# A change to a kernel

A Trainium2 kernel in raw Bass. Each change is traced through the code before it is run; then its result is given, and at the end why.

## The inputs

From the reference program:

~~~python
D_MODEL = 1024
BATCH = 1
SEQ = 512
DEPTH = 1
N_META = 16
CHUNK = 128
PAD_FRONT = CHUNK - N_META
D_MIX = D_MODEL
RET_HEADS = 4
RET_DK = D_MIX // 2 // RET_HEADS
RET_DV = D_MIX // 2 // RET_HEADS
MLSTM_HEADS = 4
MLSTM_DH = D_MIX // 2 // MLSTM_HEADS
CONV_K = 5
N_EXPERTS = 16
EC_CAPACITY = 2
D_FF = 128 * ((8 * D_MODEL // 3 + 127) // 128)
ROPE_BASE = 10000.0
EPS = 1e-6
NEG = -1e30
RET_QK = RET_HEADS * RET_DK
RET_V = RET_HEADS * RET_DV
ML_W = MLSTM_HEADS * MLSTM_DH
N_GATES = 4 * MLSTM_HEADS
PROJ_SIZES = (RET_QK, RET_QK, RET_V, RET_V, ML_W, ML_W, ML_W, ML_W, N_GATES)
PROJ_COLS = sum(PROJ_SIZES)
SPLIT_AT = tuple(int(s) for s in np.cumsum(PROJ_SIZES)[:-1])
N_MEM = 256
SSD_D_INNER = D_MODEL
SSD_HEAD_DIM = 64
SSD_HEADS = SSD_D_INNER // SSD_HEAD_DIM
SSD_GROUPS = 4
SSD_HEADS_PER_GROUP = SSD_HEADS // SSD_GROUPS
SSD_STATE = 128
SSD_CONV = 4
SSD_CHUNK = 128
SSD_CONV_DIM = SSD_D_INNER + 2 * SSD_GROUPS * SSD_STATE
DIL_HEADS_PER_GROUP = 4
def setup_inputs(seed=0):
    out = dict(first_inputs(seed))
    for name, value in second_inputs(seed + 1).items():
        if name != "x":
            out[name + "_2"] = value
    return out
def setup_inputs(seed=0):
    import zlib
    import numpy as np
    out = dict(_drawn_inputs(seed))
    spreads = {}
    factors = {'conv_b': 3.337,
     'dil_q_norm_w_2': 6.268,
     'dil_k_norm_w_2': 6.015,
     'mem_norm_w_2': 5.351,
     'mem_q_norm_w_2': 7.268,
     'mem_k_norm_w_2': 5.875,
     'ssd_conv_b_2': 8.0,
     'ssd_d_2': 8.0,
     'ssd_norm_w_2': 5.457,
     'norm_ffn_w_2': 3.942}
    for name, (base, spread) in spreads.items():
        noise = np.random.default_rng([zlib.crc32(name.encode()), seed]).standard_normal(out[name].shape)
        drawn = base * np.exp(spread * noise) if base else spread * noise
        out[name] = jnp.asarray(drawn.astype(out[name].dtype))
    for name, factor in factors.items():
        out[name] = (out[name] * factor).astype(out[name].dtype)
    return out
~~~

## The kernel

This version passes the check below. Parts that the changes do not touch are left out, as marked.

~~~python
from contextlib import ExitStack, contextmanager
import concourse.bass as bass
from concourse import mybir
ALU = mybir.AluOpType
ACT = mybir.ActivationFunctionType
F32 = mybir.dt.float32
I32 = mybir.dt.int32
U32 = mybir.dt.uint32
F32R = mybir.dt.float32r
AX_X = mybir.AxisListType.X
P = 128
D = 1024
KD = D // P
SEQ = 512
META = 16
TOK = SEQ + META
# ... lines 17 to 19 left out
NT = SEQ // P
# ... lines 21 to 29 left out
REL_W = REL_BASE + TOK
# ... lines 31 to 41 left out
class Stage:
# ... lines 43 to 49 left out
    def sb(self, name, shape, dt=F32, side="left"):
        return self.stack.enter_context(self.nc.sbuf_tensor(f"{self.name}_{name}", shape, dt, side=side,
                                                            align_bytes=MATMUL_ALIGN if dt == F32R else 32))
    def ps(self, name, shape, dt=F32):
        return self.stack.enter_context(self.nc.psum_tensor(f"{self.name}_{name}", shape, dt))
    def sem(self, name):
        return self.nc.alloc_semaphore(f"{self.name}_{name}")
# ... lines 57 to 61 left out
    before = nc.snapshot_sems()
# ... lines 63 to 66 left out
        self.eng, self.sem, self.n = eng, sem, 0
# ... lines 68 to 75 left out
def load(nc, name, pairs):
    with Stage(nc, name) as st:
        landed = st.sem("landed")
# ... lines 79 to 84 left out
def normalise(nc, name, x, tiles, gain_col, ident, xT, gain_row=None, kept=None, feed=None, prime=False, loads=(), late_loads=(),
# ... lines 86 to 88 left out
    with Stage(nc, name) as st:
# ... lines 90 to 100 left out
        dve_order, loaded, late_in, side_in = (st.sem(s) for s in ("dve_order", "loaded", "late_in", "side_in"))
# ... lines 102 to 268 left out
        self.col, self.rows, self.parts, self.tokens, self.after = col, rows, parts, tokens, after
# ... lines 270 to 284 left out
def project(nc, name, chunks, wide=256, k_max=KD):
# ... lines 286 to 293 left out
    with Stage(nc, name) as st:
        raw = st.sb("raw", [P, 2, k_max, wide])
# ... lines 296 to 370 left out
SIDES = 3
class Feed:
    def __init__(self, nc, st, name, chunks, banks=3, wide=256, k_max=KD, pause=(), lead=0, side=(NT, 256),
# ... lines 374 to 376 left out
        self.first, self.last = {}, {}
# ... lines 378 to 399 left out
        if ring is None:
            ring = (st.sb(name + "_raw", [P, 2, k_max, wide]), st.sb(name + "_high", [P, 2, k_max, wide], F32R),
                    st.sb(name + "_low", [P, 2, k_max, wide], F32R))
        self.raw, self.high, self.low = ring
# ... lines 404 to 445 left out
        kp, nk, cols = self.chunks[c][0].shape
# ... lines 447 to 460 left out
    def sp(self, sp, r=0, rounds=1):
        for t in self.share("sp", r, rounds):
            n = self.job_at.get(t - self.lag - 1, -1)
            if n in self.stores:
                eng, count = self.place[n]
                sp.wait_ge(self.taken[eng], count)
                sp.dma_start(self.jobs[n][1].store, self.staged(n)).then_inc(self.stored[self.stores[n] % 4], 16)
            for c in range(self.loads()):
                if t == (0 if c < 2 else self.split_tick(c - 2)) and c not in self.loaded:
                    if c >= 2:
                        sp.wait_ge(self.low_done, c - 1)
                    owner, at = self.chunk(c)
                    sp.dma_start(owner.slot_of(owner.raw, at), owner.chunks[at][0]).then_inc(owner.raw_in[at % 2], 16)
            for k, c in enumerate(self.sides):
                before = self.last[self.sides[k - SIDES]] if k >= SIDES else None
                if t == (0 if before is None else self.when[before] + self.lag + 1):
                    if before is not None:
                        self.wait_for(sp, before)
                    sp.dma_start(self.side[:, k % SIDES, :, :], self.chunks[c][3]
                                 ).then_inc(self.side_in[k % SIDES], 16)
        if self.at["sp"] == self.ticks and r == rounds - 1 and self.kept is None:
            self.all_stored(sp)
# ... lines 483 to 520 left out
    def take_out(self, engine, which, n):
# ... lines 522 to 525 left out
        if n in self.stores:
# ... lines 527 to 529 left out
            ins = job.emit(self.nc, self.view(n), self.staged(n))
        elif c in self.sides:
            k = self.sides.index(c)
            engine.wait_ge(self.side_in[k % SIDES], 16 * (k // SIDES + 1))
            ins = job.emit(self.nc, self.view(n), self.side[:, k % SIDES, :, :])
        else:
            ins = job.emit(self.nc, self.view(n))
# ... lines 537 to 601 left out
    def load(self, name, pairs, ticks, before=None):
        landed = self.nc.alloc_semaphore(name + "_landed")
# ... lines 604 to 611 left out
def split_of(st, name, shape, side="left"):
# ... lines 613 to 650 left out
def retention(nc, io, rqk, rv, rg, y, feed, rg_last, h_pairs, h_back):
# ... lines 652 to 657 left out
    with Stage(nc, "ret") as st:
# ... lines 659 to 663 left out
        diag = st.sb("diag", [P, REL_W])
        arg = st.sb("arg", [P, REL_W])
# ... lines 666 to 676 left out
        landed, trig_in, rot_half, rotated, abs_done, soft_done, arg_done = (
            st.sem(s) for s in ("landed", "trig_in", "rot_half", "rotated", "abs_done", "soft_done", "arg_done"))
        exp_done, decay_ready, scored, weighted_ready, key_mixed, mix_out = (
            st.sem(s) for s in ("exp_done", "decay_ready", "scored", "weighted_ready", "key_mixed", "mix_out"))
        var_ready, root_ready, dve_order, act_order = (
# ... lines 682 to 871 left out
def mlstm_gates(nc, io, cols, gates16, gates, ident, g_col, exp_col, scratch, feed):
    with Stage(nc, "mlg") as st:
# ... lines 874 to 880 left out
        moved, abs_done, soft_done, rows_done, turn_done, copied, stored, dve_order, act_order = (
# ... lines 882 to 960 left out
def mlstm(nc, io, qk, v1, mo, y, g_col, exp_col, max_dram, feed, mo_last):
# ... lines 962 to 966 left out
    ring = 4
    W = P + 1
    with Stage(nc, "mls") as st:
        raw = st.sb("raw", [P, n_t, TOK])
        arg = st.sb("arg", [P, 3, TOK])
        weight = st.sb("weight", [P, 2, n_t, TOK])
        max_rows = st.sb("max_rows", [P, ring, TOK])
        keep = st.sb("keep", [P, 2, P])
# ... lines 975 to 981 left out
        landed, scored, raw_ready, arg_ready, exp_ready, weight_ready, mix_done, mix_out = (
            st.sem(s) for s in ("landed", "scored", "raw_ready", "arg_ready", "exp_ready", "weight_ready",
                                "mix_done", "mix_out"))
        var_ready, root_ready, gn_in, dve_order = (
# ... lines 986 to 993 left out
        with nc.Block() as block:
# ... lines 995 to 1044 left out
            def _(dve):
# ... lines 1046 to 1048 left out
                def exponents(p, n):
                    h, d = passes[p]
                    i, rows, col = order_of[n]
                    m = p * n_t + n
                    lo, hi = span(d, col, rows)
                    if m >= 3:
                        dve.wait_ge(weight_ready, m - 2)
                    if n == 0:
                        dve.wait_ge(max_in[p // 2 % 2], 32 * (p // 4 + 1))
                    dve.tensor_scalar(arg[:rows, m % 3, lo:hi], max_rows[:rows, p % ring, lo:hi],
                                      g_col[:rows, i, d * HEADS + h:d * HEADS + h + 1], 0.0,
                                      ALU.subtract, ALU.max).then_inc(arg_ready, 1)
# ... lines 1061 to 1168 left out
def turn_rows(nc, name, x, tiles, ident, xT, k_tiles=KD, feed=None):
# ... lines 1170 to 1217 left out
def route(nc, io, h, h_dram, u, u_dram, router_p, ident, slot_gate, slot_tok, ring):
    n_t = len(ALL_TILES)
    with Stage(nc, "route") as st:
# ... lines 1221 to 1228 left out
        small = st.ps("small", [P, 512])
# ... lines 1230 to 1234 left out
        dve_order = st.sem("dve_order")
        with nc.Block() as block:
# ... lines 1237 to 1270 left out
            def _(dve):
                order = InOrder(dve, dve_order)
                dve.tensor_copy(by_expert[:, 0:SEQ], router_p[:EXPERTS, 0:SEQ]).then_inc(taken, 1)
                dve.tensor_copy(by_expert[:, SEQ:SEQ + META], router_p[:EXPERTS, SEQ:SEQ + META]).then_inc(taken, 1)
# ... lines 1275 to 1279 left out
                dve.tensor_tensor(logits[:, :, :], logits[:, :, :],
                                  top1[:, :].unsqueeze(2).broadcast_to([P, n_t, EXPERTS]),
                                  ALU.subtract).then_inc(shifted, 1)
# ... lines 1283 to 1303 left out
            def _(act):
                act.wait_ge(shifted, 1)
                act.activation(logits[:, :, :], logits[:, :, :], ACT.Exp).then_inc(exp_done, 1)
                for q in range(FF_RING):
                    act.wait_ge(ring.raw_in[q], 16)
                    for half in range(2):
                        act.copy(ring.half_of(ring.high, q, half), ring.half_of(ring.raw, q, half)
                                 ).then_inc(ring.high_done, 1)
# ... lines 1312 to 1319 left out
class ExpertRing:
# ... lines 1321 to 1326 left out
        self.raw = st.sb("expert_raw", [P, FF_RING, KD * FF_CHUNK])
# ... lines 1328 to 1347 left out
    def load(self, sp, e, q):
# ... lines 1349 to 1351 left out
        sp.dma_start(self.slot_of(self.raw, q)[:, 0:KD * width], src).then_inc(self.raw_in[q % FF_RING], 16)
# ... lines 1353 to 1359 left out
def expert_ffn(nc, io, u_dram, slot_gate, slot_tok, ident, h_dram, ring):
# ... lines 1361 to 1363 left out
    block_of, half_of, raw, high, low, raw_in, high_done, low_done = (
        ring.block_of, ring.half_of, ring.raw, ring.high, ring.low, ring.raw_in, ring.high_done, ring.low_done)
    with Stage(nc, "ffn") as st:
# ... lines 1367 to 1412 left out
        with nc.Block() as block:
# ... lines 1414 to 1524 left out
            def _(act):
# ... lines 1526 to 1531 left out
                def expert(e, first=False):
                    for q in range(FF_NB):
                        if q >= FF_RING or not first:
                            act.wait_ge(block_used, e * FF_NB + q + 1)
                            act.wait_ge(raw_in[q % FF_RING], (e * per_slot + q // FF_RING) * 16 + 16)
                            for h in range(2):
                                act.copy(half_of(high, q, h), half_of(raw, q, h)).then_inc(high_done, 1)
# ... lines 1539 to 1565 left out
            def _(dve):
# ... lines 1567 to 1574 left out
                def expert(e, first=False):
                    for q in range(FF_NB):
                        for h in range(2 if q >= FF_AHEAD or not first else 0):
                            dve.wait_ge(high_done, (e * FF_NB + q) * 2 + h + 1)
                            ring.make_low(dve, q, h).then_inc(low_done, 1)
# ... lines 1580 to 1597 left out
                def take_x(e, a):
                    dve.wait_ge(x_high_done, 2 * e + a + 1)
                    dve.tensor_tensor(x_part(x_low, a), x_turned_part(), x_part(x_high, a).bitcast(F32),
                                      ALU.subtract).then_inc(x_low_done, 1)
# ... lines 1602 to 1607 left out
def first_block(nc, io, h, h_dram, ident, dbg=None):
# ... lines 1609 to 1613 left out
    with Stage(nc, "b1") as st:
        cols = st.sb("cols", [P, COLS_1_N])
# ... lines 1616 to 1622 left out
        with Stage(nc, "mix") as mx:
# ... lines 1624 to 1641 left out
            def convolved(t):
                def taps(nc):
# ... lines 1644 to 1648 left out
                    for j in range(CONV_K):
                        tap = cols[:, w0 + t * CONV_K + j:w0 + t * CONV_K + j + 1]
                        moved = late["padded"][:, t % 2, j:j + TOK]
                        if j == 0:
                            ins = nc.vector.tensor_scalar(out, moved, tap, cols[:, b0 + t:b0 + t + 1],
                                                          ALU.mult, ALU.add)
                        else:
                            nc.vector.wait_ge(conv_step, (CONV_K - 1) * t + j)
                            ins = nc.vector.scalar_tensor_tensor(out, moved, tap, out, ALU.mult, ALU.add)
                        ins.then_inc(conv_step if j < CONV_K - 1 else conv_done, 1)
# ... lines 1659 to 1752 left out
        with Stage(nc, "moe") as s1:
            ring = ExpertRing(io, s1)
# ... lines 1755 to 1772 left out
SSD_HEADS = 16
SSD_HD = D // SSD_HEADS
SSD_GROUPS = 4
SSD_RATIO = SSD_HEADS // SSD_GROUPS
# ... lines 1777 to 1787 left out
ROT_HALF = ROT // 2
# ... lines 1789 to 1804 left out
def rms_groups(nc, name, xs, groups, width, gain, feed=None):
    n = len(xs)
    with Stage(nc, name) as st:
        squares = st.sb("squares", [P, 2, groups * width])
        ssq = st.sb("ssq", [P, n, groups])
        squared, summed, inverted, rooted, dve_order = (
            st.sem(s) for s in ("squared", "summed", "inverted", "rooted", "dve_order"))
        def grouped(ap):
            return ap.rearrange("p (g w) -> p g w", g=groups)
        with nc.Block() as block:
            @block.scalar
            def _(act):
                for i in range(n):
                    if i >= 2:
                        act.wait_ge(summed, i - 1)
                    act.activation(squares[:, i % 2, :], xs[i], ACT.Square).then_inc(squared, 1)
# ... lines 1821 to 1859 left out
def memory_path(nc, feed, ticks, ident, mem, mem_gain, mem_uT, mkv, mq, y_ssd, ssdS, mqT, mkT, q_gain, k_gain, loads, x_reload):
# ... lines 1861 to 1868 left out
    with Stage(nc, "mpath") as st:
# ... lines 1870 to 1883 left out
        dve_order = st.sem("dve_order")
# ... lines 1885 to 1890 left out
        with nc.Block() as block:
            @block.sync
            def _(sp):
# ... lines 1894 to 1900 left out
                dst, at, landed = x_reload
                sp.dma_start(dst, at).then_inc(landed, 16)
# ... lines 1903 to 1993 left out
            def _(dve):
                order = InOrder(dve, dve_order)
                def ssd_rows(i):
                    dve.wait_ge(ssd_high, i + 1)
                    dve.tensor_tensor(ssdS[1][:, :, cols(i)], turned_of(i, KD), ssdS[0][:, :, cols(i)].bitcast(F32),
                                      ALU.subtract).then_inc(slot_free, 1)
# ... lines 2000 to 2008 left out
                def mem_rows(i):
                    dve.wait_ge(mem_high, i + 1)
                    dve.tensor_tensor(mem_uT[1][:, :, cols(i)], gained[i], mem_uT[0][:, :, cols(i)].bitcast(F32),
                                      ALU.subtract).then_inc(mem_low, 1)
# ... lines 2013 to 2059 left out
                inverted(k_ssq, k_summed, n_mem, k_inverted)
                feed.dve(dve, 16, ticks)
                dve.wait_ge(k_rooted, 1)
                for i in range(n_mem):
                    norm(mkv[:, i, 0:MEM_W], k_ssq[:, i, :], k_gain, k_normed)
                feed.dve(dve, 17, ticks)
                for i in range(n_mem):
                    take_turned(first_k + i, mkT[:, :, cols(i)])
# ... lines 2068 to 2074 stand in the diff
        acum = st.sb("acum", [SSD_HEADS, SEQ])
        ones = st.sb("ones", [SSD_HEADS, SEQ])
        a = st.sb("a", [SSD_HEADS, 1])
        dt_col = st.sb("dt_col", [P, NT, SSD_HEADS])
        small = st.ps("small", [P, NT, 2, SSD_HEADS])
        turned = st.ps("turned", [P, 2, D])
# ... lines 2081 to 2086 stand in the diff
            def _(dve):
                order = InOrder(dve, dve_order)
                order(dve.memset(ones[:, :], 1.0))
                order(dve.tensor_scalar(dt_raw[:, :], dt_raw[:, :], cols[:SSD_HEADS, bias:bias + 1], None, ALU.add))
                dve.scalar_tensor_tensor(soft[:, :], dt_raw[:, :], -1.0, dt_raw[:, :], ALU.mult,
                                         ALU.max).then_inc(abs_done, 1)
                dve.wait_ge(soft_done, 1)
                order(dve.scalar_tensor_tensor(dt[:, :], dt_raw[:, :], 0.0, soft[:, :], ALU.max, ALU.add))
                dve.wait_ge(a_done, 1)
                order(dve.tensor_scalar(soft[:, :], dt[:, :], a[:, :], -1.0, ALU.mult, ALU.mult))
# ... lines 2097 to 2103 stand in the diff
                    dve.wait_ge(x_turned, i + 1)
                    order(dve.tensor_copy(xs[:, i, :], turned[:, i % 2, :]))
                    dve.sem_inc(x_out, 1)
                    order(dve.tensor_tensor(
                        x_dt[:, i, :].rearrange("p (h e) -> p h e", h=SSD_HEADS),
                        xs[:, i, :].rearrange("p (h e) -> p h e", h=SSD_HEADS),
                        dt_col[:, i, :].unsqueeze(2).broadcast_to([P, SSD_HEADS, SSD_HD]), ALU.mult))
                    feed.dve(dve, i, NT)
            @block.scalar
            def _(act):
                order = InOrder(act, act_order)
                act.activation(a[:, :], cols[:SSD_HEADS, a_log:a_log + 1], ACT.Exp).then_inc(a_done, 1)
                act.wait_ge(abs_done, 1)
                order(act.activation(soft[:, :], soft[:, :], ACT.Exp, scale=-1.0))
                act.activation(soft[:, :], soft[:, :], ACT.Ln, bias=1.0).then_inc(soft_done, 1)
# ... lines 2119 to 2123 left out
            def _(pe):
                def turn_x(i):
                    if i >= 2:
                        pe.wait_ge(x_out, i - 1)
                    for k in range(KD):
                        last = pe.transpose(turned[:, i % 2, k * P:(k + 1) * P], xbc[:, k, i * P:(i + 1) * P],
# ... lines 2130 to 2135 left out
                pe.wait_ge(rows_done, 1)
                for i in range(NT):
                    pe.transpose(small[:, i, 0, :], acum[:, i * P:(i + 1) * P], ident[:SSD_HEADS, :SSD_HEADS])
                    last = pe.transpose(small[:, i, 1, :], dt[:, i * P:(i + 1) * P], ident[:SSD_HEADS, :SSD_HEADS])
                last.then_inc(cols_turned, 1)
                feed.pe(pe, 2, 4)
                turn_x(2)
                feed.pe(pe, 3, 4)
# ... lines 2144 to 2186 stand in the diff
            @block.scalar
            def _(act):
                for p in range(SSD_HEADS):
                    g = p // SSD_RATIO
                    if p % SSD_RATIO == 0:
                        if p:
                            act.wait_ge(weight_ready, NT * p)
                        for n in range(NT):
# ... lines 2195 to 2225 stand in the diff
                    dve.scalar_tensor_tensor(y[:, :, part], y[:, :, part], skip[:, p:p + 1],
# ... lines 2227 to 2242 stand in the diff
                    feed.dve(dve, p, SSD_HEADS)
                take_out(SSD_HEADS - 1)
                dve.wait_ge(mix_out, SSD_HEADS)
                feed.wait_for(dve, z_end - 1)
                for i in range(NT):
                    order(dve.tensor_tensor(y[:, i, :], y[:, i, :], z[:, i, :], ALU.mult))
            @block.tensor
            def _(pe):
                def score(g):
                    for n in range(NT):
                        m = g * NT + n
                        if m >= 2:
                            pe.wait_ge(raw_ready, m - 1)
                        pe.matmul(scores[:, m % 2, n * P:], xbc[:, KD + g, n * P:(n + 1) * P],
                                  xbc[:, KD + SSD_GROUPS + g, n * P:SEQ], start=True, stop=True
                                  ).then_inc(scored, 1)
                def mix(p):
                    pe.wait_ge(weight_ready, NT * (p + 1))
                    if p >= 2:
                        pe.wait_ge(mix_out, p - 1)
                    for i in range(NT):
                        for n in range(i + 1):
                            last = pe.matmul(mixed[:, p % 2, i * SSD_HD:(i + 1) * SSD_HD], weight[:, p % 2, n, i * P:(i + 1) * P],
                                             x_dt[:, n, p * SSD_HD:(p + 1) * SSD_HD], start=(n == 0), stop=(n == i))
                        last.then_inc(mix_done, 1)
                score(0)
                for p in range(SSD_HEADS):
                    feed.pe(pe, p, SSD_HEADS)
                    if p % SSD_RATIO == SSD_RATIO - 1 and p + 1 < SSD_HEADS:
                        score(p // SSD_RATIO + 1)
                    mix(p)
def rope(nc, io, qk, feed):
# ... lines 2275 to 2278 left out
    with Stage(nc, "rope") as st:
# ... lines 2280 to 2284 left out
        rest = st.sb("rest", [P, 2, NT, ROT_HALF])
        a, b, c, d = (st.sb(s, [P, heads, ROT_HALF]) for s in "abcd")
        landed, reduced, sines, dve_order = (st.sem(s) for s in ("landed", "reduced", "sines", "dve_order"))
        with nc.Block() as block:
            @block.sync
            def _(sp):
                sp.dma_start(pos_i[:, :], io["positions"]).then_inc(landed, 16)
                sp.dma_start(inv[:, :], io["c_inv"].partition_broadcast(P)).then_inc(landed, 16)
                feed.sp(sp)
                sp.wait_ge(landed, 32)
            @block.vector
            def _(dve):
                order = InOrder(dve, dve_order)
                dve.wait_ge(landed, 32)
# ... lines 2299 to 2326 left out
            def _(act):
                feed.act(act, 0, 4)
                act.wait_ge(reduced, 1)
                act.activation(rest[:, :, :, :], rest[:, :, :, :], ACT.Sin).then_inc(sines, 1)
# ... lines 2331 to 2337 left out
def attend(nc, name, units, ident, groups, wide, scale, s, pT, feed):
    n_u = len(units)
    rounds = n_u + 2
    with Stage(nc, name) as st:
# ... lines 2342 to 2346 left out
        scored, masked, peaked, exped, turn_done, turn_out, mix_done, mix_out, dve_order = (
            st.sem(x) for x in ("scored", "masked", "peaked", "exped", "turn_done", "turn_out", "mix_done",
                                "mix_out", "dve_order"))
        with nc.Block() as block:
            @block.tensor
            def _(pe):
                def score(u):
# ... lines 2354 to 2359 left out
                    last.then_inc(scored, 1)
# ... lines 2361 to 2371 left out
                def mix(u):
                    _, w, _, values, out = units[u]
                    pe.wait_ge(turn_out, (u + 1) * groups)
                    if u:
                        pe.wait_ge(mix_out, u)
# ... lines 2377 to 2380 left out
                    last.then_inc(mix_done, 1)
# ... lines 2382 to 2390 left out
            def _(dve):
                order = InOrder(dve, dve_order)
                for u in range(rounds):
                    if u < n_u:
                        _, w, mask, _, _ = units[u]
                        dve.wait_ge(scored, u + 1)
# ... lines 2397 to 2407 left out
                    if u >= 2:
                        v, out = u - 2, units[u - 2][4]
                        dve.wait_ge(mix_done, v + 1)
                        order(dve.reciprocal(total[:, v % 4:v % 4 + 1], total[:, v % 4:v % 4 + 1]))
                        dve.tensor_scalar(out, mixed[:, 0:out.shape[1]], total[:, v % 4:v % 4 + 1], None,
                                          ALU.mult).then_inc(mix_out, 1)
                    feed.dve(dve, u, rounds)
            @block.scalar
            def _(act):
                for u in range(rounds):
                    if 1 <= u <= n_u:
                        v, w = u - 1, units[u - 1][1]
                        if v >= 2:
                            act.wait_ge(mix_done, v - 1)
# ... lines 2422 to 2425 left out
                    if u < n_u:
                        w = units[u][1]
                        act.wait_ge(peaked, u + 1)
                        if u >= 4:
                            act.wait_ge(mix_out, u - 3)
# ... lines 2431 to 2456 left out
def query_scores(nc, io, x, hn, hnT, ident, v, ix, late, table):
    hc = 2 * PEER_HEADS
    ring = 3
    now = hc - LATE
    w_q = io["peer_w_query_2"][0].rearrange("(k p) c -> p k c", p=P)
    with Stage(nc, "query") as st:
# ... lines 2463 to 2466 left out
        scored, sc_taken = (st.sem(s) for s in ("scored", "sc_taken"))
        dve_order = InOrder(nc.vector, st.sem("best_order"))
        def job(c):
            def emit(nc, ps):
                if c >= ring:
                    nc.scalar.wait_ge(scored, c - ring + 1)
                return nc.scalar.copy(qT[:, c % ring, :], ps)
            def score(nc):
# ... lines 2475 to 2479 left out
                last.then_inc(scored, 1)
            def take(nc):
                nc.scalar.wait_ge(scored, c + 1)
# ... lines 2483 to 2491 left out
        feed = Feed(nc, st, "proj_query", [(w_q[:, :, n * 256:(n + 1) * 256], hnT, [job(2 * n), job(2 * n + 1)])
                                           for n in range(PEER_HEADS)], banks=2, lead=1, dve_first=True)
# ... lines 2494 to 2498 left out
        feed.run(last=table.first_loads)
# ... lines 2500 to 2524 left out
    last = SEL_PIECES - 1
# ... lines 2526 to 2529 left out
    before = {"dot": ("finish", 0), "coef": ("dot", PEER_SLOTS - 1), "acc": ("coef", 0)}
# ... lines 2531 to 2572 left out
        self.raw = st.sb("table_raw", [P, PR_RAW, 2 * D])
# ... lines 2574 to 2580 left out
class Selection:
    def __init__(self, nc, io, st, found, late, match, cand):
# ... lines 2583 to 2598 left out
        self.selected, self.top_ready, self.exp_ready, self.finished = (
            st.sem(x) for x in ("selected", "top_ready", "exp_ready", "finished"))
        self.order = InOrder(self.dve, st.sem("sel_order"))
# ... lines 2602 to 2607 left out
        H, T, order, dve = PEER_HEADS, PEER_TOP, self.order, self.dve
# ... lines 2609 to 2651 left out
    def finish(self, i, turned):
        H, T, order, dve = PEER_HEADS, PEER_TOP, self.order, self.dve
        dve.wait_ge(self.exp_ready, i + 1)
# ... lines 2655 to 2663 left out
def peer_experts(nc, io, hn, hnT, h, ident, found, late, table, a_dram, g_dram, h_dram, out):
# ... lines 2665 to 2675 left out
    with Stage(nc, "peer") as st:
        raw, raw_in = table.raw, table.raw_in
# ... lines 2678 to 2700 left out
        high_done, low_done, scored, summed, gelu_done = (
            st.sem(x) for x in ("high_done", "low_done", "scored", "summed", "gelu_done"))
# ... lines 2703 to 2735 left out
        def used(engine, q):
            if q < PAIRS:
                engine.wait_ge(scored, 2 * (q + 1))
            else:
                engine.wait_ge(summed, q - PAIRS + 1)
        with nc.Block() as block:
            @block.sync
            def _(sp):
                sp.dma_start(select.iota[:, :], io["c_iota128"].partition_broadcast(P)).then_inc(select.iota_in, 16)
# ... lines 2745 to 2831 left out
            def _(pe):
# ... lines 2833 to 2849 left out
                for q in range(PAIRS):
# ... lines 2851 to 2853 left out
                    for j in range(2):
# ... lines 2855 to 2872 left out
                        last.then_inc(scored, 1)
# ... lines 2874 to 2897 left out
            def _(act):
                for q in range(PEER_BLOCKS + 2):
                    if q < PEER_BLOCKS:
# ... lines 2901 to 2903 left out
                        for half in range(2):
                            cols = slice(half * D, (half + 1) * D)
                            act.copy(high[:, q % 2, cols], raw[:, q % PR_RAW, cols]).then_inc(high_done, 1)
                    b = q - 2
                    if 0 <= b < PAIRS:
                        for j in range(2):
                            tile = 2 * b + j
                            act.wait_ge(scored, tile + 1)
# ... lines 2912 to 2915 left out
                    for task in (plan[q - 1] if 1 <= q <= PEER_BLOCKS else ()):
# ... lines 2917 to 2931 left out
                        elif task[0] == "sel" and task[2] == last_piece:
                            i = task[1]
                            act.wait_ge(select.top_ready, i + 1)
                            act.activation(select.top[:, i % 2, :, :], select.top[:, i % 2, :, :], ACT.Exp
                                           ).then_inc(select.exp_ready, 1)
# ... lines 2937 to 2939 left out
                    for task in (plan[q] if q < PAIRS else ()):
                        if task[0] == "g":
# ... lines 2942 to 2953 left out
                            for t in range(G_TOK):
                                col = task[2] * G_TOK + t
                                act.wait_ge(distance, n * G_TOK + t + 1)
                                act.activation(onehot[:, n % AB_RING, 1, t, :], onehot[:, n % AB_RING, 1, t, :],
                                               ACT.Relu, scale=turned[:, i, 3, col:col + 1],
                                               bias=turned[:, i, 2, col:col + 1]).then_inc(gated, 1)
                    b = q - PAIRS
                    if 0 <= b < PAIRS:
                        act.wait_ge(product_done, b + 1)
                        if b == 0:
                            act.wait_ge(scored, 2 * PAIRS)
                        act.copy(c_high[:, b % 2, :, :], a_tile[:, b % 2, :, :]).then_inc(c_high_done, 1)
            @block.vector
            def _(dve):
                accumulated = 0
                for q in range(PEER_BLOCKS):
# ... lines 2970 to 2972 left out
                    if 0 <= b < PAIRS:
                        dve.wait_ge(c_high_done, b + 1)
                        dve.tensor_tensor(c_low[:, b % 2, :, :], a_tile[:, b % 2, :, :],
                                          c_high[:, b % 2, :, :].bitcast(F32), ALU.subtract).then_inc(c_low_done, 1)
# ... lines 2977 to 3026 left out
def final_norms(nc, io, h_dram, x, others, ident, uT, feed):
    with Stage(nc, "fin") as st:
# ... lines 3029 to 3036 left out
        others_in, cleared, dve_order = (st.sem(s) for s in ("others_in", "cleared", "dve_order"))
# ... lines 3038 to 3044 left out
        with nc.Block() as block:
            @block.sync
            def _(sp):
                sp.dma_start(x[:, 0, :], h_dram[META:META + P, :]).then_inc(x_in[0], 16)
                sp.dma_start(gains[:, 0, :], io["final_g_row"].partition_broadcast(P)).then_inc(gain_in[0], 16)
# ... lines 3050 to 3079 left out
            def _(dve):
                order = InOrder(dve, dve_order)
                dve.memset(ssq[:, :, :], 1.0).then_inc(cleared, 1)
                for s in range(NT + 2):
# ... lines 3084 to 3099 left out
                    if s >= 2:
                        dve.wait_ge(high_done, s - 1)
                        dve.tensor_tensor(part(uT[1], s - 2), turned_of(s - 2), part(uT[0], s - 2).bitcast(F32),
                                          ALU.subtract).then_inc(low_done, 1)
# ... lines 3104 to 3118 left out
def second_block(nc, io, x, h_dram, ident, out, dbg=None):
# ... lines 3120 to 3123 left out
    acum_dram = nc.dram_tensor("scratch_acum", [SSD_HEADS, SEQ], F32).ap()
# ... lines 3125 to 3127 left out
    with Stage(nc, "b2") as st:
        cols = st.sb("cols", [P, COLS_2_N])
# ... lines 3130 to 3132 left out
        with Stage(nc, "branches") as br:
            normed = Stage(nc, "normed")
            uT = split_of(normed, "uT", [P, KD, SEQ], side="right")
            ring = (br.sb("proj_raw", [P, 2, KD, 256]), br.sb("proj_high", [P, 2, KD, 256], F32R),
# ... lines 3137 to 3157 left out
            def split_merged(t):
                def take_high(nc):
                    nc.scalar.copy(source["merged"][0][:, t, :], merged[:, t, :]).then_inc(merged_high, 1)
                def take_low(nc):
                    nc.vector.wait_ge(merged_high, t + 1)
                    nc.vector.tensor_tensor(source["merged"][1][:, t, :], merged[:, t, :],
                                            source["merged"][0][:, t, :].bitcast(F32), ALU.subtract
# ... lines 3165 to 3179 left out
            def added(n, i, rows, col):
                cols = slice(n * 256, (n + 1) * 256)
# ... lines 3182 to 3197 left out
            merge_feed = Feed(nc, br, "proj_br", branch(1, "w_dil_br_2", lambda: dilS, True) + [
                (w_kv[:, :, n * 256:(n + 1) * 256], lambda: mem_uT, mkv_jobs(n)) for n in range(2 * MEM_W // 256)] +
                branch(0, "w_ssd_br_2", lambda: ssdS) + branch(2, "w_mem_br_2", lambda: source["mem"], last=True) + [
                (w_o[:, :, n * 256:(n + 1) * 256], whole_merged, [added(n, *t) for t in SEQ_TILES])
                for n in range(D // 256)], pause=[mem_end], side=(2, SEQ), ring=ring, primed=True, offset=1)
            gate_feed.primes(merge_feed)
            qkv_staging = normed.sb("qkv_staging", [P, 4, 256], side="right")
            branch_sems = nc.snapshot_sems()
            with Stage(nc, "ssdbuf") as s1:
                y = x[:, 0:NT, :]
# ... lines 3208 to 3214 stand in the diff
                def convolved(t):
                    def emit(nc, ps):
                        a = acc[:, t % 2, :]
                        if t >= 2:
                            nc.vector.wait_ge(silu_done, t - 1)
                        done = SSD_CONV * t
                        for back in range(SSD_CONV):
                            j = SSD_CONV - 1 - back
                            tap = cols[:, w0 + t * SSD_CONV + j:w0 + t * SSD_CONV + j + 1]
                            if back == 0:
                                ins = nc.vector.tensor_scalar(a, ps, tap, cols[:, b0 + t:b0 + t + 1],
                                                              ALU.mult, ALU.add)
                            else:
                                nc.vector.wait_ge(conv_done, done + back - t)
                                ins = nc.vector.scalar_tensor_tensor(a[:, back:SEQ], ps[:, 0:SEQ - back], tap,
                                                                     a[:, back:SEQ], ALU.mult, ALU.add)
                            if j:
                                ins.then_inc(conv_done, 1)
                        return ins
                    def second(nc):
                        nc.scalar.activation(xbc[:, t, :], acc[:, t % 2, :], ACT.Silu).then_inc(silu_done, 1)
# ... lines 3236 to 3245 left out
                chunks.append((w_cols(OFF_DT, SSD_HEADS), uT, [
                    Job("channel", 0, SSD_HEADS, lambda nc, ps: nc.vector.tensor_copy(dt_raw[:, :], ps), "dve")]))
                chunks += [(w_cols(n * 256, 256), uT, turned_z(n)) for n in range(D // 256)]
                chunks += [(w_cols(OFF_DQ + n * 256, 256), uT, kept_qkv(n)) for n in range(3 * DIL_W // 256)]
                ssd_feed = feed = Feed(nc, s1, "proj_ssd", chunks, lead=1, dve_first=True, ring=ring, kept=qkv_staging)
                feed.primes(gate_feed)
                n_xbc = XBC_TILES + 1
                z_end = n_xbc + NT * (D // 256)
                def store_x(sp):
                    sp.dma_start(x_dram, x[:, 0:NT, :]).then_inc(x_stored, 16)
                feed.allot(1)
                final_norms(nc, io, h_dram, x, [(cols[:, :], io["p_cols_2"])], ident, uT, feed)
                feed.run_to(n_xbc + feed.lag + 1, store_x)
# ... lines 3259 to 3267 stand in the diff
                rms_groups(nc, "ssd_norm", [y[:, i, :] for i in range(NT)], SSD_GROUPS, D // SSD_GROUPS,
                           gain_row[:, :], feed)
                feed.run()
                if dbg: dbg("y_ssd", y[:, :, :])
                y_ssd = y
            mq = br.sb("mq", [P, NT, MEM_W])
            dilS = split_of(br, "dilS", [P, dil_k, SEQ])
            with Stage(nc, "dilbuf") as s1:
                qkv = s1.sb("qkv", [P, NT, 3 * DIL_W])
                y = x[:, NT, :].rearrange("p (i c) -> p i c", i=NT)
                q_gain = s1.sb("q_gain", [P, DIL_HD])
                k_gain = s1.sb("k_gain", [P, DIL_HD])
                mask = s1.sb("mask", [P, len(DIL), SEQ])
                feed = gate_feed
                feed.attach(s1)
                feed.load("load_dil", [(qkv[:, :, :], qkv_dram.rearrange("i p c -> p i c")),
                                       (q_gain[:, :], io["dil_q_row"].partition_broadcast(P)),
                                       (k_gain[:, :], io["dil_k_row"].partition_broadcast(P)),
# ... lines 3286 to 3291 left out
                qkT = s1.sb("qkT", [P, 2 * DIL_W // P, SEQ])
# ... lines 3293 to 3297 left out
                for i in range(NT):
                    w = (i + 1) * P
                    for j in range(DIL_J):
# ... lines 3301 to 3306 left out
                        units.append((pieces, w, mask[:, :, SEQ - w:SEQ],
# ... lines 3308 to 3318 left out
            with own_semaphores(nc), Stage(nc, "merge") as s1:
# ... lines 3320 to 3325 left out
                gated, merged_high, merged_low = (s1.sem(s) for s in ("gated", "merged_high", "merged_low"))
                x_back = s1.sem("x_back")
# ... lines 3328 to 3377 left out
        ident = st.sb("ident", [P, P])
# ... lines 3379 to 3454 left out
    arrays, io = {}, {}
    for name, a in {**constants(), **layouts({k: np.asarray(v) for k, v in inputs.items()})}.items():
        arrays[f"in_{name}"] = np.ascontiguousarray(a)
        io[name] = nc.dram_tensor(f"in_{name}", a.shape, mybir.dt.from_np(a.dtype), kind="ExternalInput").ap()
# ... lines 3459 to 3462 left out
~~~

## The check

Each version is built for the chip and then run in the instruction-level simulator with its race detector on. The run must end, and the outputs must be finite and agree with the reference within bounds. A version can fail by a data race, a semaphore race, a deadlock, NaN or inf, wrong values, a read of memory that it has not written, or a refusal by the build. The simulator fills memory that was never written with NaN and refuses most reads of bytes that still belong to an earlier tile.

## Change 1, to the kernel above

~~~diff
--- before.py
+++ after.py
@@ -2068,7 +2068,7 @@
                     feed.dve(dve, 18 + i, ticks)
                 for t in range(18 + n_mem, ticks):
                     feed.dve(dve, t, ticks)
-def ssd_prepare(nc, io, cols, dt_raw, xbc, ident, acum_col, xs, x_dt, scratch, x_stored, feed):
+def ssd_prepare(nc, io, cols, dt_raw, xbc, ident, less_col, xs, x_dt, scratch, x_stored, feed, keep, skip):
     with Stage(nc, "ssp") as st:
         dt = st.sb("dt", [SSD_HEADS, SEQ])
         soft = st.sb("soft", [SSD_HEADS, SEQ])
@@ -2081,6 +2081,7 @@
         abs_done, soft_done, a_done, rows_done, cols_turned, x_turned, x_out, stored, dve_order, act_order = (
             st.sem(s) for s in ("abs_done", "soft_done", "a_done", "rows_done", "cols_turned", "x_turned", "x_out",
                                 "stored", "dve_order", "act_order"))
+        consts_in = st.sem("consts_in")
         bias, a_log = COLS_2["dt_bias"][0], COLS_2["a_log"][0]
         with nc.Block() as block:
             @block.vector
@@ -2097,7 +2098,7 @@
                 dve.tensor_tensor_scan(acum[:, :], ones[:, :], soft[:, :], 0.0, ALU.mult, ALU.add
                                        ).then_inc(rows_done, 1)
                 dve.wait_ge(cols_turned, 1)
-                order(dve.tensor_copy(acum_col[:, :, :], small[:, :, 0, :]))
+                order(dve.tensor_scalar(less_col[:, :, :], small[:, :, 0, :], -1.0, None, ALU.mult))
                 order(dve.tensor_copy(dt_col[:, :, :], small[:, :, 1, :]))
                 dve.wait_ge(x_stored, 16)
                 for i in range(NT):
@@ -2144,43 +2145,45 @@
                 turn_x(3)
             @block.sync
             def _(sp):
+                sp.dma_start(keep[:, :, :], io["c_keep"]).then_inc(consts_in, 16)
+                sp.dma_start(skip[:, :], io["ssd_d_row"].partition_broadcast(P)).then_inc(consts_in, 16)
                 feed.sp(sp, 0, 2)
                 sp.wait_ge(rows_done, 1)
                 sp.dma_start(scratch, acum[:, :]).then_inc(stored, 16)
                 feed.sp(sp, 1, 2)
                 sp.wait_ge(stored, 16)
-def ssd(nc, io, xbc, acum_dram, acum_col, x_dt, z, y, feed, z_end):
+                sp.wait_ge(consts_in, 32)
+def ssd(nc, io, xbc, acum_dram, less_col, x_dt, z, y, feed, z_end, keep, skip):
     ring = 2 * SSD_RATIO
     with Stage(nc, "ssd") as st:
         raw = st.sb("raw", [P, NT, SEQ])
-        arg = st.sb("arg", [P, 3, SEQ])
+        arg = st.sb("arg", [P, 6 * P])
+        diag = st.sb("diag", [P, 2, NT, P])
+        diag_ready, rest_ready = st.sem("diag_ready"), st.sem("rest_ready")
         weight = st.sb("weight", [P, 2, NT, SEQ])
-        keep = st.sb("keep", [P, 2, P])
-        skip = st.sb("skip", [P, SSD_HEADS])
+        def rest_of(n):
+            return (slice(0, 3 * P), slice(3 * P, 5 * P), slice(5 * P, 6 * P))[n]
         scores = st.ps("scores", [P, 2, 512])
         mixed = st.ps("mixed", [P, 2, 512])
-        landed, scored, raw_ready, arg_ready, exp_ready, weight_ready, mix_done, mix_out, dve_order = (
-            st.sem(s) for s in ("landed", "scored", "raw_ready", "arg_ready", "exp_ready", "weight_ready",
-                                "mix_done", "mix_out", "dve_order"))
+        scored, raw_ready, exp_ready, weight_ready, mix_done, mix_out, dve_order = (
+            st.sem(s) for s in ("scored", "raw_ready", "exp_ready", "weight_ready", "mix_done", "mix_out", "dve_order"))
         rows_in = [st.sem("rows_in0"), st.sem("rows_in1")]
         with nc.Block() as block:
             @block.sync
             def _(sp):
                 def rows_of(group):
                     if group >= 2:
-                        sp.wait_ge(arg_ready, NT * SSD_RATIO * (group - 1))
+                        sp.wait_ge(exp_ready, NT * SSD_RATIO * (group - 1))
                     for hd in range(group * SSD_RATIO, (group + 1) * SSD_RATIO):
                         sp.dma_start(xbc[:, hd % ring, :], acum_dram[hd:hd + 1, :].partition_broadcast(P)
                                      ).then_inc(rows_in[group % 2], 16)
                 rows_of(0)
-                sp.dma_start(keep[:, :, :], io["c_keep"]).then_inc(landed, 16)
-                sp.dma_start(skip[:, :], io["ssd_d_row"].partition_broadcast(P)).then_inc(landed, 16)
+                feed.sp(sp, 0, SSD_HEADS)
                 rows_of(1)
-                for p in range(SSD_HEADS):
+                for p in range(1, SSD_HEADS):
                     feed.sp(sp, p, SSD_HEADS)
                     if p in (SSD_RATIO, 2 * SSD_RATIO):
                         rows_of(p // SSD_RATIO + 1)
-                sp.wait_ge(landed, 32)
             @block.gpsimd
             def _(pool):
                 feed.pool(pool)
@@ -2195,31 +2198,46 @@
                             act.wait_ge(scored, g * NT + n + 1)
                             act.copy(raw[:, n, n * P:], scores[:, (g * NT + n) % 2, n * P:]).then_inc(raw_ready, 1)
                     for n in range(NT):
-                        m = p * NT + n
-                        act.wait_ge(arg_ready, m + 1)
-                        act.activation(arg[:, m % 3, n * P:], arg[:, m % 3, n * P:], ACT.Exp
-                                       ).then_inc(exp_ready, 1)
+                        if n == 0 and p % SSD_RATIO == 0:
+                            act.wait_ge(rows_in[g % 2], 16 * SSD_RATIO * (g // 2 + 1))
+                        if n == NT - 1:
+                            act.wait_ge(diag_ready, p + 1)
+                            ins = act.activation(diag[:, p % 2, :, :], diag[:, p % 2, :, :], ACT.Exp)
+                        else:
+                            if p:
+                                act.wait_ge(rest_ready, (NT - 1) * (p - 1) + n + 1)
+                            ins = act.activation(arg[:, rest_of(n)], xbc[:, p % ring, (n + 1) * P:], ACT.Exp,
+                                                 bias=less_col[:, n, p:p + 1])
+                        ins.then_inc(exp_ready, 1)
                     feed.act(act, p, SSD_HEADS)
             @block.vector
             def _(dve):
                 order = InOrder(dve, dve_order)
-                dve.wait_ge(landed, 32)
-                def exponents(p, n):
-                    m = p * NT + n
-                    if m >= 3:
-                        dve.wait_ge(weight_ready, m - 2)
-                    if n == 0 and p % SSD_RATIO == 0:
+                def clamped(p):
+                    if p >= 2:
+                        dve.wait_ge(weight_ready, NT * (p - 1))
+                    if p % SSD_RATIO == 0:
                         group = p // SSD_RATIO
                         dve.wait_ge(rows_in[group % 2], 16 * SSD_RATIO * (group // 2 + 1))
-                    dve.tensor_scalar(arg[:, m % 3, n * P:], xbc[:, p % ring, n * P:], acum_col[:, n, p:p + 1], 0.0,
-                                      ALU.subtract, ALU.min).then_inc(arg_ready, 1)
+                    for n in range(NT):
+                        last = dve.tensor_scalar(diag[:, p % 2, n, :], xbc[:, p % ring, n * P:(n + 1) * P],
+                                                 less_col[:, n, p:p + 1], 0.0, ALU.add, ALU.min)
+                    last.then_inc(diag_ready, 1)
                 def weigh(p, n):
-                    m = p * NT + n
-                    dve.wait_ge(exp_ready, m + 1)
+                    rest = slice((n + 1) * P, SEQ)
                     if p >= 2:
                         dve.wait_ge(mix_done, NT * (p - 1))
-                    dve.tensor_tensor(weight[:, p % 2, n, n * P:], arg[:, m % 3, n * P:], raw[:, n, n * P:],
-                                      ALU.mult).then_inc(weight_ready, 1)
+                    if n < NT - 1:
+                        dve.wait_ge(exp_ready, p * NT + n + 1)
+                        dve.tensor_tensor(weight[:, p % 2, n, rest], arg[:, rest_of(n)], raw[:, n, rest], ALU.mult
+                                          ).then_inc(rest_ready, 1)
+                    else:
+                        dve.wait_ge(exp_ready, p * NT + NT)
+                        for k in range(NT):
+                            if k < NT - 1:
+                                dve.wait_ge(rest_ready, (NT - 1) * p + k + 1)
+                            last = dve.tensor_tensor(weight[:, p % 2, k, k * P:(k + 1) * P], diag[:, p % 2, k, :],
+                                                     raw[:, k, k * P:(k + 1) * P], ALU.mult).then_inc(weight_ready, 1)
                 def take_out(p):
                     part = slice(p * SSD_HD, (p + 1) * SSD_HD)
                     dve.wait_ge(mix_done, NT * (p + 1))
@@ -2227,16 +2245,16 @@
                                              mixed[:, p % 2, 0:NT * SSD_HD].rearrange("p (i e) -> p i e", i=NT),
                                              ALU.mult, ALU.add).then_inc(mix_out, 1)
                 for p in range(SSD_HEADS):
-                    exponents(p, 0)
-                    exponents(p, 1)
+                    if p == 0:
+                        clamped(0)
+                    if p + 1 < SSD_HEADS:
+                        clamped(p + 1)
                     if p % SSD_RATIO == 0:
                         dve.wait_ge(raw_ready, NT * (p // SSD_RATIO + 1))
                         for n in range(NT):
                             order(dve.tensor_tensor(raw[:, n, n * P:(n + 1) * P], raw[:, n, n * P:(n + 1) * P],
                                                     keep[:, 0, :], ALU.mult))
                     for n in range(NT):
-                        if n + 2 < NT:
-                            exponents(p, n + 2)
                         weigh(p, n)
                     if p:
                         take_out(p - 1)
@@ -3208,7 +3226,9 @@
                 z = s1.sb("z", [P, NT, D])
                 xbc = s1.sb("xbc", [P, XBC_TILES, SEQ])
                 dt_raw = s1.sb("dt_raw", [SSD_HEADS, SEQ])
-                acum_col = s1.sb("acum_col", [P, NT, SSD_HEADS])
+                less_col = s1.sb("less_col", [P, NT, SSD_HEADS])
+                keep = s1.sb("keep", [P, 2, P])
+                skip = s1.sb("skip", [P, SSD_HEADS])
                 acc = s1.sb("acc", [P, 2, SEQ])
                 conv_done, silu_done, x_stored = s1.sem("conv_done"), s1.sem("silu_done"), s1.sem("x_stored")
                 w0, b0 = COLS_2["conv_w"][0], COLS_2["conv_b"][0]
@@ -3259,9 +3279,10 @@
                 with Stage(nc, "ssdbuf2") as s2:
                     x_dt = s2.sb("x_dt", [P, NT, D])
                     feed.allot(6)
-                    ssd_prepare(nc, io, cols, dt_raw, xbc, ident, acum_col, y, x_dt, acum_dram, x_stored, feed)
+                    ssd_prepare(nc, io, cols, dt_raw, xbc, ident, less_col, y, x_dt, acum_dram, x_stored, feed,
+                                keep, skip)
                     feed.allot(34)
-                    ssd(nc, io, xbc, acum_dram, acum_col, x_dt, z, y, feed, z_end)
+                    ssd(nc, io, xbc, acum_dram, less_col, x_dt, z, y, feed, z_end, keep, skip)
                 gain_row = s1.sb("gain_row", [P, D])
                 feed.load("load_ssd_g", [(gain_row[:, :], io["ssd_g_row"].partition_broadcast(P))], 3)
                 feed.allot(8)
~~~

### Trace

1. Hunks in order.
- `ssd_prepare` signature: `acum_col` becomes `less_col`; `keep`, `skip` passed in.
- New semaphore `consts_in`.
- `less_col = -small[:, :, 0, :]` by `tensor_scalar` from PSUM.
- SP of `ssd_prepare` loads `keep`, `skip`, waits 32. `ssd`: `arg` becomes [P, 768]; new `diag` [P,2,4,128], `diag_ready`, `rest_ready`; `landed`, `arg_ready` removed; `rows_of` waits on `exp_ready`; `feed.sp` round 0 moved before `rows_of(1)`.
- ACT: three Exp from `xbc` into `arg`, one Exp on `diag`. DVE: `clamped`, new `weigh`.
- Main DVE loop: `clamped(p+1)` one head ahead.
- `keep`, `skip`, `less_col` allocated in `s1`; calls updated.

2. `keep`/`skip`: two DMAs give 32, and `sp.wait_ge(consts_in, 32)` is the full count. Both land before SP leaves the `ssd_prepare` block. `less_col` is written under that name by an `order(...)` instruction with one PSUM input, fp32: legal on VectorE.

3. Space: `arg` drops from 6144 to 3072 bytes, `diag` adds 4096; `keep` and `skip` (1088 bytes) move to `s1` and live longer. Growth is about 1 KiB; the total cannot be formed from the printed lines.

4. Shapes. n=0: `arg[:, 0:384]` against `xbc[..., 128:512]`, 384 wide. n=1: 384:640 against 256:512, 256 wide. n=2: 640:768 against 384:512, 128 wide. `weigh` uses the same `rest` widths. The bias `less_col[:, n, p:p+1]` is a [128,1] fp32 pointer, which the Trainium skill, "ScalarE: Activation LUTs", allows as bias.

5. Values: can the unclamped Exp overflow? `soft = dt * a * -1` with dt ≥ 0 and a = exp(a_log) > 0, so `acum` is non-increasing along tokens. Off-diagonal columns are tokens ≥ (n+1)·128, rows are tokens below that, so `acum[col] - acum[row]` ≤ 0 and exp ≤ 1. The diagonal keeps `ALU.min` 0. `x + (-c)` equals `x - c`. No overflow, same function.

6. Counts. `exp_ready` rises 4 per head, `weight_ready` 4 per head (now all in the `n == 3` branch), `rest_ready` 3 per head, `diag_ready` 1 per head. PE `mix(p)` waits `weight_ready ≥ 4(p+1)`; the rest writes of `weight` are covered because diag write k waits `rest_ready ≥ 3p+k+1` for k = 0..2, and the third of these is 3p+3, all rest writes.

7. `arg` reuse: ACT (p,n) waits `rest_ready ≥ 3(p-1)+n+1`. p=1, n=0: 1, the read by `weigh(0,0)`. p=15, n=2: 45, the read by `weigh(14,2)`. DVE read waits `exp_ready ≥ 4p+n+1`, the matching Exp. Both directions close.

8. `diag` reuse: `clamped(p)` waits `weight_ready ≥ 4(p-1)`, the diag reads of head p-2 in the same slot; p=2 waits 4, p=15 waits 56. Those reads waited on `exp_ready`, so the in-place Exp of p-2 is also done. ACT waits `diag_ready ≥ p+1`; only the fourth `tensor_scalar` increments. The first three ride on the order of one engine's queue; the passing code's signal on a last instruction is printed only for PE, so this is a smaller open point.

9. `xbc` ring overwrite: `rows_of(2)` waits `exp_ready ≥ 16`, the diag Exp of head 3, which followed `diag_ready ≥ 4`, so DVE's reads of slots 0..3 for heads 0..3 are done, and ACT's 16 activations are counted. `rows_of(3)` waits 32, head 7, slots 4..7. ACT's own read of `xbc` waits `rows_in[g%2] ≥ 64(g//2+1)`, the full count of four DMAs; g=2 waits 128, and those DMAs are issued only after `exp_ready ≥ 16`, past ACT's first wait on 64. DVE's wait on 64 in `clamped(0)` precedes `diag_ready` 1, also ordered.

10. Cycle around `rows_of(2)`? DVE at p=7 runs `clamped(8)`, waiting `rows_in[0] ≥ 128`. SP issues that at its p=4 after `feed.sp(sp, 4)` and `exp_ready ≥ 16`, long satisfied. `clamped(12)` at p=11 needs `rows_of(3)` at SP's p=8, needing `exp_ready ≥ 32`, reached at head 7. `clamped(4)` at p=3 needs `rows_of(1)`, issued after `feed.sp(sp, 0)`. Feed round 0 on SP may wait for `low_done`, whose producer is left out; if DVE makes it in its round 0, that precedes p=3. No cycle on the printed lines.

11. Cycle around `raw`: ACT at p=4 waits `weight_ready ≥ 16`, made by DVE `weigh(3,3)`, which needs `exp_ready ≥ 16` from ACT head 3, and comes after `clamped(4)` (`weight_ready ≥ 12`, `rows_in[1] ≥ 64`). All reachable. DVE at p=4 runs `clamped(5)` (16), then waits `raw_ready ≥ 8`, from ACT's copies, which need `scored` 5..8. PE `score(1)` at p=3 precedes `mix(3)`: m=4 waits `raw_ready ≥ 3`, m=5 ≥ 4, m=6 ≥ 5. The fifth copy needs `weight_ready ≥ 16`, i.e. `weigh(3,·)`, which waits `mix_done ≥ 8` (mix(1)), issued earlier on PE. `take_out(3)` comes later, at p=4. No cycle.

12. WAR on `raw`: ACT's copy at p=4 overwrites `raw` after `weight_ready ≥ 16`, which includes `rest_ready ≥ 12` and the four diag reads. Closed.

13. WAR on `weight`: every `weigh(p,n)` waits `mix_done ≥ 4(p-1)`, mix(p-2) complete in the same slot. Closed for p=2 (4) to p=15 (56).

14. Semaphore waits by intermediate value. `rest_ready`, `weight_ready`, `diag_ready` come from DVE alone and `exp_ready` from ACT alone, each instruction incrementing by 1 on one FIFO queue, so each value maps to one instruction. `last = ....then_inc(...)` in `weigh` is unused.

15. Removed `dve.wait_ge(landed, 32)`: its duty passes to step 2. Removed `weight_ready ≥ m-2` guarded the old `arg` ring, replaced in steps 7 and 8. The masking of the diagonal `raw` blocks remains under `order(...)` before the diag multiplies.

16. Returning to step 8: the three unsignalled `tensor_scalar` writes into `diag[:, p%2, 0..2, :]` are read by ACT after a signal on the fourth. The Trainium skill, "PSUM — Partial Sum Buffer", calls the VectorE queue strict FIFO and says engine-attached updates fire on completion; "VectorE: DVE Perf Modes" says the next op does not issue until the pipe empties. So the three finished before the fourth completes. Disjoint blocks, no write-after-write among them.

17. Weighing. No certain fault follows from the printed lines. The riskiest new access is ACT's Exp reading all of `diag[:, p % 2]`, closed by `act.wait_ge(diag_ready, p + 1)` on the last of four in-order DVE writes; next is the DMA overwrite of `xbc` slots now read by two engines, closed by `sp.wait_ge(exp_ready, 16·(group-1))`. Residual risks are a detector flag on the unsignalled writes and the small space growth. The forecast is a pass.

Verdict before the run: it passes the check (chance of passing: 77 in 100).

### Result

The version passed the check. It also gave the right result on a Trainium2 chip.

## Why change 1 passed

A near version produced NaN or inf:

~~~text
NonfiniteError: dt.float32@ssdbuf_xbc_set:[[8192, 128], [1, 512]]_acted has 120 nonfinite elements, 0.18310546875%
~~~

From that version to this one (the hunks that bear on the fault; one other is left out):

~~~diff
--- before.py
+++ after.py
@@ -2195,22 +2199,44 @@
                             act.copy(raw[:, n, n * P:], scores[:, (g * NT + n) % 2, n * P:]).then_inc(raw_ready, 1)
                     for n in range(NT):
-                        m = p * NT + n
-                        if m >= 3:
-                            act.wait_ge(weight_ready, m - 2)
                         if n == 0 and p % SSD_RATIO == 0:
                             act.wait_ge(rows_in[g % 2], 16 * SSD_RATIO * (g // 2 + 1))
-                        act.activation(arg[:, m % 3, n * P:], xbc[:, p % ring, n * P:], ACT.Exp,
-                                       bias=less_col[:, n, p:p + 1]).then_inc(exp_ready, 1)
+                        if n == NT - 1:
+                            act.wait_ge(diag_ready, p + 1)
+                            ins = act.activation(diag[:, p % 2, :, :], diag[:, p % 2, :, :], ACT.Exp)
+                        else:
+                            if p:
+                                act.wait_ge(rest_ready, (NT - 1) * (p - 1) + n + 1)
+                            ins = act.activation(arg[:, rest_of(n)], xbc[:, p % ring, (n + 1) * P:], ACT.Exp,
+                                                 bias=less_col[:, n, p:p + 1])
+                        ins.then_inc(exp_ready, 1)
                     feed.act(act, p, SSD_HEADS)
             @block.vector
             def _(dve):
                 order = InOrder(dve, dve_order)
+                def clamped(p):
+                    if p >= 2:
+                        dve.wait_ge(weight_ready, NT * (p - 1))
+                    if p % SSD_RATIO == 0:
+                        group = p // SSD_RATIO
+                        dve.wait_ge(rows_in[group % 2], 16 * SSD_RATIO * (group // 2 + 1))
+                    for n in range(NT):
+                        last = dve.tensor_scalar(diag[:, p % 2, n, :], xbc[:, p % ring, n * P:(n + 1) * P],
+                                                 less_col[:, n, p:p + 1], 0.0, ALU.add, ALU.min)
+                    last.then_inc(diag_ready, 1)
                 def weigh(p, n):
-                    m = p * NT + n
-                    dve.wait_ge(exp_ready, m + 1)
+                    rest = slice((n + 1) * P, SEQ)
                     if p >= 2:
                         dve.wait_ge(mix_done, NT * (p - 1))
-                    dve.scalar_tensor_tensor(weight[:, p % 2, n, n * P:], arg[:, m % 3, n * P:], 1.0,
-                                             raw[:, n, n * P:], ALU.min, ALU.mult).then_inc(weight_ready, 1)
+                    if n < NT - 1:
+                        dve.wait_ge(exp_ready, p * NT + n + 1)
+                        dve.tensor_tensor(weight[:, p % 2, n, rest], arg[:, rest_of(n)], raw[:, n, rest], ALU.mult
+                                          ).then_inc(rest_ready, 1)
+                    else:
+                        dve.wait_ge(exp_ready, p * NT + NT)
+                        for k in range(NT):
+                            if k < NT - 1:
+                                dve.wait_ge(rest_ready, (NT - 1) * p + k + 1)
+                            last = dve.tensor_tensor(weight[:, p % 2, k, k * P:(k + 1) * P], diag[:, p % 2, k, :],
+                                                     raw[:, k, k * P:(k + 1) * P], ALU.mult).then_inc(weight_ready, 1)
                 def take_out(p):
                     part = slice(p * SSD_HD, (p + 1) * SSD_HD)
@@ -2220,4 +2246,8 @@
                                              ALU.mult, ALU.add).then_inc(mix_out, 1)
                 for p in range(SSD_HEADS):
+                    if p == 0:
+                        clamped(0)
+                    if p + 1 < SSD_HEADS:
+                        clamped(p + 1)
                     if p % SSD_RATIO == 0:
                         dve.wait_ge(raw_ready, NT * (p // SSD_RATIO + 1))
~~~

The place most open to failure is the unclamped Exp on ScalarE. By the code, `acum` is a running sum of `dt * a * -1`, so it never rises along tokens. The exponent `xbc + less_col` is therefore sure to be at most 0 only where the column token is not earlier than the row token. The slice `xbc[:, p % ring, (n + 1) * P:]` confines the unclamped Exp to such columns. The diagonal blocks go through `clamped`, whose `0.0, ALU.add, ALU.min` caps the argument before `ACT.Exp` runs on `diag`.

The near version applied Exp to `xbc[:, p % ring, n * P:]`, diagonal block included, and capped only afterwards with `1.0 ... ALU.min, ALU.mult`. Where a column token precedes the row token the exponent is positive, and large values overflow fp32. The message names an activation result on `xbc` with pattern `[1, 512]`, a width only n = 0 has; 120 of 128 × 512 = 65536 elements is 0.183 %. Those elements likely lie in columns 0 to 127.

The deciding rule comes from the message: a nonfinite intermediate stops the run even when a later min would cap it. Whether that later cap gives right outputs on a chip is not shown.

The trace in hindsight. Step 5 decided it: unclamped Exp only from column (n+1)·128 on, `ALU.min` 0 kept on the diagonal. Step 17 ranked synchronisation higher and omitted this risk.

Of the lines that step 16 cites, the one on the pipe emptying does not carry "So the three finished before the fourth completes", since the Trainium skill, "VectorE: DVE Perf Modes", says that drain is not a data-visibility fence; the strict FIFO queue and the update that fires on completion do carry it. The detector accepted the single `diag_ready` increment, and the chip result was right.

Step 10 rested on left-out lines (the producer of `low_done`), and step 3 formed no total. The run settles these: it built, ended and raised no race.

To carry over. When a change folds a subtraction into the bias of an Exp and drops the clamp in front of it, work out the sign of the argument over each column block the slice covers, masked blocks included. A min applied after the Exp still leaves an inf on the way.
